# A change to a kernel

A Trainium2 kernel in raw Bass. Each change is traced through the code before it is run; then its result is given, and at the end why.

## The inputs

From the reference program:

~~~python
D_MODEL = 1024
BATCH = 1
SEQ = 512
DEPTH = 1
HG_HEADS = 8
HG_DK = 128
HG_DV = 128
HG_CHUNK = 64
RET_HEADS = 4
RET_DK = 256
RET_DV = 512
RET_CHUNK = 128
ROPE_BASE = 10000.0
PEER_HEADS = 8
PEER_NKEYS = 128
PEER_N_EXPERTS = PEER_NKEYS * PEER_NKEYS
PEER_QDIM = 256
PEER_HALF = PEER_QDIM // 2
PEER_TOPK = 16
PEER_BLOCK = 128
NORM_EPS = 1e-6
IN_SIZES = (HG_HEADS * HG_DK, HG_HEADS * HG_DK, HG_HEADS * HG_DV, HG_HEADS * HG_DV,
            RET_HEADS * RET_DK, RET_HEADS * RET_DK, RET_HEADS * RET_DV, RET_HEADS * RET_DV,
            D_MODEL, D_MODEL)
IN_WIDTH = (2 * HG_HEADS * HG_DK + 2 * HG_HEADS * HG_DV + 2 * RET_HEADS * RET_DK
            + 2 * RET_HEADS * RET_DV + 2 * D_MODEL)
CHUNK = 64
Q_BLOCK = 128
MIX = D_MODEL
W_LRU = MIX // 2
LRU_BLOCKS = 8
LRU_BW = W_LRU // LRU_BLOCKS
LRU_C = 8.0
CONV_A = 4
SB_HEADS = 4
SB_DH = MIX // 4 // SB_HEADS
SB_W = SB_HEADS * SB_DH
DF_HEADS = 4
DF_DV = MIX // 4 // DF_HEADS
DF_DQK = DF_DV // 2
CONV_FF = 3
def setup_inputs(seed=0):
    out = dict(first_inputs(seed))
    for name, value in second_inputs(seed + 1).items():
        if name != "x":
            out[name + "_2"] = value
    return out
def setup_inputs(seed=0):
    import zlib
    import numpy as np
    out = dict(_drawn_inputs(seed))
    spreads = {}
    factors = {'hg_norm_w': 3.133,
     'norm1_g_2': 3.236,
     'conv_a_b_2': 8.264,
     'b_rgate_2': 35.489,
     'b_igate_2': 33.208,
     'lam_k1_2': 8.0,
     'subln_g_2': 28.252,
     'norm2_g_2': 11.278,
     'conv_ff_b_2': 23.251,
     'final_g_2': 22.973}
    for name, (base, spread) in spreads.items():
        noise = np.random.default_rng([zlib.crc32(name.encode()), seed]).standard_normal(out[name].shape)
        drawn = base * np.exp(spread * noise) if base else spread * noise
        out[name] = __import__('jax').numpy.asarray(drawn.astype(out[name].dtype))
    for name, factor in factors.items():
        out[name] = (out[name] * factor).astype(out[name].dtype)
    return out
~~~

## The kernel

This version passes the check below. Parts that the changes do not touch are left out, as marked.

~~~python
import numpy as np
import concourse.bass as bass
from concourse import mybir
F32 = mybir.dt.float32
F32R = mybir.dt.float32r
U32 = mybir.dt.uint32
ACT = mybir.ActivationFunctionType
ALU = mybir.AluOpType
AX = mybir.AxisListType
P = 128
D = 1024
T = 512
KT = D // P
TT = T // P
EPS = 1e-6
HG_HEADS, HG_DK = 8, 128
RET_HEADS, RET_DK, RET_DV = 4, 256, 512
PEER_HEADS, TOPK, NKEYS = 8, 16, 128
CHOICES = PEER_HEADS * TOPK
# ... lines 20 to 31 stand in the diff
FF = 2816
FF_TILES = FF // P
LAM_INIT = 0.8 - 0.6 * float(np.exp(-0.3 * 0))
LEVELS = [0, 64, 32, 16, 8, 4, 2, 1]
# ... lines 36 to 44 left out
TAB = {}
# ... lines 46 to 51 left out
STREAM = (("hf", 8), ("hq", 8), ("hi", 8), ("rqk", 16), ("rv", 16), ("gates", 16), ("hg", 8), ("w_hg", 8),
          ("rg", 16), ("w_ret", 16), ("w_out", 8), ("peer_q", 16), ("experts", 256),
          ("in_2", 12), ("values_2", 4), ("late_2", 4), ("out_2", 8), ("up", 44), ("down", 22))
N_STREAM = sum(n for _, n in STREAM)
RAW = 4
class Count:
    def __init__(self, eng, passed):
        self.eng, self.passed, self.base, self.loops = eng, passed, {}, []
    def alone(self):
        if self.loops:
            self.eng.sem_inc(self.passed, 1)
    def due(self, sem, n=1, back=0):
        self.base[sem.name] = self.base.get(sem.name, 0) + n
        value = least = self.base[sem.name] - back
        for reg, deltas, first in self.loops:
            step = deltas.get(sem.name, 0)
            if step:
                value = value + reg * step
                least += step * first
        assert least >= 0 or isinstance(value, int), sem.name
        return max(value, 0) if isinstance(value, int) else value
    def once(self, body, *args):
        before = dict(self.base)
        body(*args)
        self.delta = {s: v - before.get(s, 0) for s, v in self.base.items() if v != before.get(s, 0)}
    def loop(self, first, end, body):
        start, delta = dict(self.base), self.delta
        self.alone()
        self.base = {s: v - first * delta.get(s, 0) for s, v in start.items()}
        with self.eng.Fori(first, end) as i:
            self.loops.append((i, delta, first))
            body(i)
            self.loops.pop()
        self.base = {s: v + (end - first) * delta.get(s, 0) for s, v in start.items()}
    def repeat(self, n, body):
        self.once(body, 0)
        if n > 1:
            self.loop(1, n, body)
def build(nc, x, weights, vectors, tables, keys, lru_gates, out):
    top = nc.sbuf_base + (-nc.sbuf_base) % 64
    limit = nc.sbuf_usable_end
    def place(name, shape, at, dtype=F32):
        size = int(np.prod(shape[1:])) * 4
        assert top + at + size <= limit, (name, top + at + size, limit)
        return nc.alloc_sbuf_tensor_at(name, shape, dtype, offset=top + at)
    KB = 1024
    w_raw = place("w_raw", [P, RAW, 1024], 0)
    w_hi = place("w_hi", [P, 2, 1024], 16 * KB, F32R)
    w_lo = place("w_lo", [P, 2, 1024], 24 * KB, F32R)
    h_hi = place("h_hi", [P, KT, T], 32 * KB, F32R)
    h_lo = place("h_lo", [P, KT, T], 48 * KB, F32R)
    X0 = 64 * KB
    resid = place("resid", [P, KT, T], X0)
    SMALL = 80 * KB
    rstd = place("rstd", [P, T], SMALL)
    sq = place("sq", [P, 2, T], SMALL + 2 * KB)
    tmp = place("tmp", [P, 2, T], SMALL + 6 * KB)
    normed_x = place("normed_x", [P, 4, T], SMALL + 2 * KB)
    ones = place("ones", [P, P], SMALL + 10 * KB)
    eps = place("eps", [P, 1], SMALL + 10 * KB + 512)
# ... lines 112 to 115 left out
    A0 = TAB0 + 4 * TAB["cos"][0]
# ... lines 117 to 119 left out
    def t_(name):
        return tab[:, TAB[name][0]:TAB[name][0] + TAB[name][1]]
# ... lines 122 to 137 left out
    lev_e, lev_z = tmp, sq
    rv = place("ret_v_then_o", [P, TT, RET_HEADS * RET_DV], A0 + 48 * KB)
# ... lines 140 to 145 left out
    decay = place("decay", [P, RET_HEADS, T], X0 + 8 * KB)
    oh_hi = place("o_hg_hi", [P, 8, T], W0, F32R)
    oh_lo = place("o_hg_lo", [P, 8, T], X0, F32R)
    ga = place("gate_a", [P, 8, T], A0 + 16 * KB)
# ... lines 150 to 156 stand in the diff
    peer_q = place("peer_q", [P, 16, T], A0 + 64 * KB)
    stage = place("gate_stage", [P, NKEYS, STAGED_TOKENS], A0 + 64 * KB)
    cand = place("cand", [P, PEER_HEADS, CANDS], SMALL + 2 * KB)
    place_f = place("place_f", [P, 4, CHOICES], SMALL + 6 * KB)
    low_f = place("low_f", [P, CHOICES], SMALL + 8 * KB)
    pick = place("pick", [P, CHOICES, TOPK], SMALL + 2 * KB)
    S1 = A0 + 96 * KB
# ... lines 164 to 168 left out
    place_u = place("place_u", [P, 4, CHOICES], S1, U32)
    row_f = place("row_f", [P, 2, CHOICES], S1 + 4 * KB)
    chosen = place("chosen", [P, 3, CHOICES], S1 + 5 * KB)
# ... lines 172 to 180 stand in the diff
    mix_lo = place("mix_lo", [P, 8, T], A0 + 56 * KB, F32R)
    B0 = A0 + 72 * KB
    lru_w = place("lru_w", [P, 8, P], B0)
    lru = [place(f"lru{n}", [P, T], B0 + (4 + 2 * n) * KB) for n in range(6)]
    sbw = place("sb_w", [P, TT, T], A0)
    sbz = [place("sb_z0", [P, TT, T], A0 + 8 * KB), place("sb_z1", [P, TT, T], B0 + 8 * KB)]
# ... lines 187 to 194 left out
    ff_hi = place("ff_hi", [P, FF_TILES, T], A0, F32R)
    ff_lo = place("ff_lo", [P, FF_TILES, T], A0 + 44 * KB, F32R)
    conv = place("conv", [P, 2, T], A0 + 88 * KB)
    act_g = place("act_g", [P, 2, T], A0 + 92 * KB)
# ... lines 199 to 209 stand in the diff
        "consts_in", "x_in", "masks_in", "cs_in", "keys_in", "lru_in"))
    distance_in, gates_out, out_done = (sem(n) for n in (
        "distance_in", "gates_out", "out_done"))
# ... lines 213 to 220 stand in the diff
        "sb_z_done", "sb_tail_done", "sb_o_done", "df_s_done", "df_pt_done", "df_o_done"))
    acc_read_act, acc_read_dve, tok_read = (sem(n) for n in (
        "acc_read_act", "acc_read_dve", "tok_read"))
    act_step, sq_done, root_done, bounds_exp, logf_done, head_ready = (sem(n) for n in (
        "act_step", "sq_done", "root_done", "bounds_exp", "logf_done", "head_ready"))
    far_q_exp, lev_exp, att_far, o_read, rvh_ready, ret_o_read = (sem(n) for n in (
        "far_q_exp", "lev_exp", "att_far", "o_read", "rvh_ready", "ret_o_read"))
    score_read, scores_copied, best_exp, gate_read, ew_hi_ready, lam_exp = (sem(n) for n in (
        "score_read", "scores_copied", "best_exp", "gate_read", "ew_hi_ready", "lam_exp"))
    lam_ready, lru_gate_read, lru_decays, lru_root, lru_gelu, sb_ln = (sem(n) for n in (
        "lam_ready", "lru_gate_read", "lru_decays", "lru_root", "lru_gelu", "sb_ln"))
    sb_exp, df_exp, df_pt_read, df_o_read = (sem(n) for n in (
# ... lines 233 to 237 left out
    halves_done, norm_scaled = sem("halves_done"), sem("norm_scaled")
# ... lines 239 to 241 left out
    hot_ready, weighted, ew_ready, x_added, resid_ready, lam_abs = (sem(n) for n in (
# ... lines 243 to 249 left out
    START, at = {}, 0
    for name, n in STREAM:
        START[name] = at
        at += n
    START["end"] = at
    ACT_READ, at = {}, 0
    for name, n in (("hf", 8), ("hq", 8), ("rqk", 16), ("gates", 16), ("hg", 8), ("rg", 16),
                    ("peer_q", 16), ("experts", NKEYS), ("in_2", 12), ("late_2", 4)):
        ACT_READ[name] = at
        at += n
    def one(t, i):
        return t[:, bass.ds(i, 1), :].rearrange("p a n -> p (a n)")
    def score_bank(tt, n):
        return bank[2 + n] if tt % 2 else bank[(6 + n) % 8]
    def f32(t):
        return t.bitcast(F32)
# ... lines 266 to 268 left out
    def _(sp):
        c = Count(sp, sp_passed)
        for n in range(4):
            sp.dma_start(resid[:, 2 * n:2 * n + 2, :], x[:, 2 * n:2 * n + 2, :]).then_inc(x_part[n], 16)
        sp.dma_start(vec[:], vectors).then_inc(consts_in, 16)
        sp.dma_start(tab[:], tables[:, 0:TAB["cos"][0]]).then_inc(consts_in, 16)
        sp.dma_start(masks[:].rearrange("p l n -> p (l n)"), tables[:, TAB["levels"][0]:TAB["levels"][0] + len(LEVELS) * P]).then_inc(masks_in, 16)
        sp.dma_start(scan_keep[:], tables[:, TAB["scan_keep"][0]:TAB["scan_keep"][0] + T]).then_inc(masks_in, 16)
        def load(i, slot):
            sp.wait_ge(split_done, c.due(split_done, 1, back=RAW))
            sp.dma_start(w_raw[:, slot, :], weights[bass.ds(i, 1), :, :].rearrange("a p n -> (a p) n")).then_inc(raw_loaded[slot], 16)
        def load_run(first, n):
            def four(i):
                for s in range(RAW):
# ... lines 283 to 321 stand in the diff
            load(N_STREAM - rest % RAW + s, s)
        for k in range(0, KT, 2):
            sp.wait_ge(final_done, c.due(final_done, 2))
            sp.dma_start(out[:, k:k + 2, :], final[:, k:k + 2, :]).then_inc(out_done, 16)
        sp.wait_ge(out_done, 16 * KT // 2)
    @block.gpsimd
    def _(pool):
        c = Count(pool, pool_passed)
        one_col = ones[:, 0:1]
        pool.wait_ge(ones_set, c.due(ones_set))
        def split(slot):
            pair = slot % 2
            pool.wait_ge(raw_loaded[slot], c.due(raw_loaded[slot], 16))
            pool.wait_ge(tile_done, c.due(tile_done, 1, back=2))
            nc.gpsimd.tensor_tensor(w_hi[:, pair, :], w_raw[:, slot, :], one_col.to_broadcast((P, 1024)), ALU.mult).then_inc(hi_split, 1)
            pool.wait_ge(hi_split, c.due(hi_split))
            nc.gpsimd.tensor_tensor(w_lo[:, pair, :], w_raw[:, slot, :], f32(w_hi[:, pair, :]), ALU.subtract).then_inc(split_done, 1)
            pool.wait_ge(split_done, c.due(split_done))
        def four(i):
# ... lines 341 to 370 stand in the diff
        mm = nc.tensor.matmul
        def settle():
            pe.wait_ge(acc_read_act, c.due(acc_read_act, 0))
            pe.wait_ge(acc_read_dve, c.due(acc_read_dve, 0))
            pe.wait_ge(tok_read, c.due(tok_read, 0))
        def three(out_, hi, lo, rhs_hi, rhs_lo, first, last):
            mm(out_, hi, rhs_hi, start=first, stop=False)
            mm(out_, hi, rhs_lo, start=False, stop=False)
            return mm(out_, lo, rhs_hi, start=False, stop=last)
        def tile_fm(p, rhs_hi, rhs_lo, acc, first=True, last=True):
            pe.wait_ge(split_done, c.due(split_done))
            for k in range(KT):
                col = slice(k * P, (k + 1) * P)
                ins = three(acc, w_hi[:, p, col], w_lo[:, p, col], rhs_hi[:, k, :], rhs_lo[:, k, :],
                            first and k == 0, last and k == KT - 1)
            ins.then_inc(tile_done, 1)
        def tiles_fm(n, rhs_hi, rhs_lo, read):
            def two(i):
                for p in range(2):
                    pe.wait_ge(read, c.due(read, 1, back=2))
                    tile_fm(p, rhs_hi, rhs_lo, bank[p][:])
            c.repeat(n // 2, two)
# ... lines 393 to 395 left out
        def first_two(rhs_hi, rhs_lo, read, ready):
            settle()
            pe.wait_ge(read, c.due(read, 2, back=2))
            pe.wait_ge(split_done, c.due(split_done, 2))
            for k in range(KT):
                ready(k)
                col = slice(k * P, (k + 1) * P)
                for p in range(2):
                    ins = three(bank[p][:], w_hi[:, p, col], w_lo[:, p, col], rhs_hi[:, k, :], rhs_lo[:, k, :], k == 0, k == KT - 1)
                    if k == KT - 1:
                        ins.then_inc(tile_done, 1)
        def h_part(k):
            pe.wait_ge(h_ready, c.due(h_ready))
# ... lines 409 to 417 stand in the diff
                pe.wait_ge(acc_read_dve, c.due(acc_read_dve, 1, back=2))
                tile_fm(n % 2, rhs_hi, rhs_lo, bank[n % 2][:])
                square_sum(n - 2)
            square_sum(KT - 2)
            square_sum(KT - 1)
        def group_tm(between=None):
            for j in range(4):
                if between and j == 2:
                    between()
                pe.wait_ge(split_done, c.due(split_done))
                for k2 in range(2):
                    k = 2 * j + k2
                    col = slice(k2 * 512, k2 * 512 + 512)
                    for tt in range(TT):
                        tok = slice(tt * P, tt * P + P)
# ... lines 433 to 435 left out
                        mm(o, h_hi[:, k, tok], w_hi[:, j % 2, col], start=k == 0, stop=False)
                        mm(o, h_hi[:, k, tok], w_lo[:, j % 2, col], start=False, stop=False)
                        ins = mm(o, h_lo[:, k, tok], w_hi[:, j % 2, col], start=False, stop=k == KT - 1)
                ins.then_inc(tile_done, 1)
# ... lines 440 to 448 stand in the diff
        dense_tm(2)
        settle()
        def tile_part(p, acc, part):
            if part == 0:
                pe.wait_ge(acc_read_act, c.due(acc_read_act, 1, back=2))
                pe.wait_ge(split_done, c.due(split_done))
            for k in (2 * part, 2 * part + 1):
                col = slice(k * P, (k + 1) * P)
                ins = three(acc, w_hi[:, p, col], w_lo[:, p, col], h_hi[:, k, :], h_lo[:, k, :], k == 0, k == KT - 1)
            if part == 3:
                ins.then_inc(tile_done, 1)
        def hgrn_head(i, p):
            def level(lhs, rhs, l):
                pe.wait_ge(lev_read, c.due(lev_read, 1, back=2))
                for j in range(TT):
                    tok = slice(j * P, j * P + P)
                    if l == 0:
                        ins = mm(bank[2][:, tok], lhs[:, tok], rhs[:, tok], start=j == 0, stop=j == TT - 1)
                    else:
                        w = LEVELS[l]
                        right = rhs[:, tok].rearrange("p (b n) -> p b n", n=2 * w)[:, :, w:2 * w]
                        ins = mm(bank[2 + l % 2][:, j * (P // 2):(j + 1) * (P // 2)], lhs[:, tok], right, start=j == 0, stop=j == TT - 1)
# ... lines 471 to 486 left out
            for j in range(TT):
                ins = mm(bank[6][:, j * P:T], head_v[p][:, j, :], att[:, j * 640:j * 640 + T - j * P], start=j == 0, stop=j == TT - 1)
# ... lines 489 to 494 left out
        def values(g):
            def sums():
                for p in range(2):
                    pe.wait_ge(sq_done, c.due(sq_done))
                    mm(bank[6 + p][:], ones[:], sq[:, p, :], start=True, stop=True).then_inc(sq_used, 1)
            group_tm(sums)
        c.repeat(RET_HEADS, values)
        settle()
        def ret_head(i):
# ... lines 504 to 513 left out
            for m in range(4):
                pe.wait_ge(ret_o_read, c.due(ret_o_read, 1, back=2))
                for j in range(TT):
                    ins = mm(bank[4 + m % 2][:, j * P:T], rvh[:, j, m * P:m * P + P], ratt[:, j * 512:j * 512 + T - j * P],
# ... lines 518 to 538 left out
        residual_fm(h_hi, h_lo, h_part)
        fresh_fm(16, acc_read_act)
        settle()
        pe.wait_ge(keys_in, c.due(keys_in, 16))
        for tt in range(TT):
            pe.wait_ge(score_read, c.due(score_read, 4, back=8))
            for n in range(16):
                ins = mm(score_bank(tt, n // 4)[:, n % 4 * P:n % 4 * P + P], peer_q[:, n, tt * P:tt * P + P], sub_keys[:, n, :],
                         start=n % 4 == 0, stop=n % 4 == 3)
            ins.then_inc(score_done, 1)
        pe.wait_ge(score_read, c.due(score_read, 0, back=4))
        def turn():
            pe.wait_ge(chosen_done, c.due(chosen_done))
# ... lines 552 to 608 stand in the diff
        def lru_gate(n):
            pe.wait_ge(conv_done, c.due(conv_done))
            pe.wait_ge(lru_gate_read, c.due(lru_gate_read, 2, back=2))
            mm(bank[6][:], lru_w[:, n, :], lru[n % 2][:], start=True, stop=True)
            mm(bank[7][:], lru_w[:, 4 + n, :], lru[n % 2][:], start=True, stop=True).then_inc(lru_gate_done, 1)
        for n in range(2):
            lru_gate(n)
            tiles_fm(2, h_hi, h_lo, acc_read_act)
# ... lines 617 to 630 left out
        def sb_tails(h):
            pe.wait_ge(sb_sp_ready, c.due(sb_sp_ready, TT))
            for j in range(TT):
                pe.wait_ge(sb_tail_read, c.due(sb_tail_read, 1, back=2))
                acc = bank[j % 2]
                for j2 in range(j, TT):
                    ins = mm(acc[:, (j2 - j) * P:T - j * P], t_("later") if j2 == j else ones[:], sbw[:, j2, 0:T - j2 * P],
                             start=j2 == j, stop=j2 == TT - 1)
                ins.then_inc(sb_tail_done, 1)
        def sb_out(h):
# ... lines 641 to 643 left out
            for j in range(TT):
                ins = mm(bank[6][head_row(h), j * P:T], val2[:, j, h * 64:h * 64 + 64], sbw[:, j, 0:T - j * P],
# ... lines 646 to 707 left out
        def down(i, first, last):
            for p in range(2):
                pe.wait_ge(split_done, c.due(split_done))
                for n in range(KT):
                    col = slice(n * P, n * P + P)
                    ins = three(bank[n][:], w_hi[:, p, col], w_lo[:, p, col], one(ff_hi, i * 2 + p), one(ff_lo, i * 2 + p),
# ... lines 714 to 722 left out
    def _(act):
        c = Count(act, act_passed)
        fn = nc.scalar.activation
        def fn_at(*args, **kw):
            c.alone()
            return fn(*args, **kw)
        def evac(n, where, func=ACT.Copy, scale=1.0, first=0):
            def two(i):
                for p in range(2):
                    act.wait_ge(tile_done, c.due(tile_done))
                    fn_at(one(where, i * 2 + (first + p)), bank[p][:], func, scale=scale).then_inc(acc_read_act, 1)
            c.repeat(n // 2, two)
        def evac_tm(groups, where):
            def group(g):
                act.wait_ge(tile_done, c.due(tile_done, 4))
                for tt in range(TT):
# ... lines 739 to 745 stand in the diff
                    act.wait_ge(each, c.due(each))
                elif k % 2 == 0:
                    act.wait_ge(x_part[k // 2], 16)
                act.wait_ge(sq_used, c.due(sq_used, 1, back=2))
# ... lines 750 to 756 stand in the diff
                fn(h_hi[:, k, :], normed_x[:, k % 4, :], ACT.Copy).then_inc(norm_hi, 1)
        act.wait_ge(eps_set, c.due(eps_set))
        norm(None)
        norm_parts()
        act.wait_ge(bounds_shifted, c.due(bounds_shifted))
        fn(tiny[:, 0:16], tiny[:, 0:16], ACT.Exp).then_inc(bounds_exp, 1)
        act.wait_ge(bounds_exp, c.due(bounds_exp))
        evac(8, hk, ACT.Sigmoid)
        evac(2, hq_, ACT.Copy, HG_DK ** -0.5)
        act.wait_ge(f_done, c.due(f_done))
        fn(hb[:], hb[:], ACT.Ln).then_inc(logf_done, 1)
        evac(6, hq_, ACT.Copy, HG_DK ** -0.5, first=2)
# ... lines 769 to 780 left out
        def hgrn_head(i, p, last=False):
# ... lines 782 to 800 left out
        def hgrn_heads(i, last=False):
# ... lines 802 to 814 left out
        def values(g):
            for p in range(2):
                fn_at(sq[:, p, :], one(hq_, g * 2 + p), ACT.Square).then_inc(sq_done, 1)
            for p in range(2):
                act.wait_ge(sq_used, c.due(sq_used))
                act.wait_ge(normed, c.due(normed, 1, back=2))
                fn(tmp[:, p, :], bank[6 + p][:], ACT.Sqrt, scale=1.0 / 128, bias=eps[:]).then_inc(root_done, 1)
            act.wait_ge(tile_done, c.due(tile_done, 4))
            for tt in range(TT):
                fn_at(rv[:, tt, bass.ds(g * 512, 512)], bank[2 + tt][:], ACT.Copy).then_inc(tok_read, 1)
# ... lines 825 to 866 left out
        act.wait_ge(tile_done, c.due(tile_done, 16))
        act.dma_start(resid[:], x).then_inc(x_in, 16)
        act.wait_ge(acc_read_dve, c.due(acc_read_dve, 16))
        norm(acc_read_dve)
        act.wait_ge(tile_done, c.due(tile_done, 8))
        norm_parts()
        evac(16, peer_q)
        for tt in range(TT):
            act.wait_ge(score_done, c.due(score_done))
            for n in range(4):
                fn(scores[:, tt, n * 4:n * 4 + 4, :].rearrange("p a n -> p (a n)"), score_bank(tt, n)[:], ACT.Copy).then_inc(score_read, 1)
# ... lines 878 to 946 stand in the diff
        fn(tiny[:, 0:4], tiny[:, 4:8], ACT.Exp).then_inc(lam_exp, 1)
        act.wait_ge(lam_exp, c.due(lam_exp))
        act.wait_ge(softplus_done, c.due(softplus_done))
        fn(tiny[:, 58:60], tiny[:, 56:58], ACT.Exp).then_inc(lam_ready, 1)
        act.wait_ge(lam_ready, c.due(lam_ready))
        evac(8, in2)
        act.wait_ge(acc_read_act, ACT_READ["in_2"] + 8)
        for n in range(LRU_TILES):
            fn(in2[:, 4 + n, :], in2[:, 4 + n, :], ACT.Gelu_apprx_tanh).then_inc(lru_gelu, 1)
# ... lines 956 to 1049 left out
    def _(dve):
        c = Count(dve, dve_passed)
        ve = nc.vector
        tt_ = ve.tensor_tensor
# ... lines 1054 to 1162 left out
        def hgrn_head(i, p, last=False):
# ... lines 1164 to 1179 left out
        def hgrn_heads(i, last=False):
# ... lines 1181 to 1200 left out
        def ret_head(i, last=False):
# ... lines 1202 to 1233 left out
        c.base[acc_read_act.name] = ACT_READ["hg"]
# ... lines 1235 to 1242 left out
        c.base[tile_done.name] = START["w_hg"]
# ... lines 1244 to 1250 left out
        for half in range(2):
# ... lines 1252 to 1259 left out
        c.base[tile_done.name] = START["w_ret"]
# ... lines 1261 to 1349 left out
        def one_hots(lot):
            def batches(i):
                for p in range(HOTS):
                    dve.wait_ge(batch_done, c.due(batch_done, 1, back=HOTS))
                    at = bass.ds((lot % LOTS) * STAGED_TOKENS + (i * HOTS + p) * TOKENS_PER_BATCH, TOKENS_PER_BATCH)
                    big = (P, TOKENS_PER_BATCH, NKEYS)
                    for key, hot in ((1, hot2), (0, hot1)) if p < HOTS - 1 else ((0, hot1),):
                        tt_(hot[:, p], chosen_t[:, key, at].unsqueeze(2).to_broadcast(big),
                            t_("iota128").unsqueeze(1).to_broadcast(big), ALU.is_equal).then_inc(hot_ready, 1)
# ... lines 1359 to 1361 left out
        for lot in range(TT * LOTS):
            tt = lot // LOTS
            if lot % LOTS == 0:
                dve.wait_ge(turned, c.due(turned))
                if tt:
                    dve.wait_ge(hot_gated, c.due(hot_gated, P // TOKENS_PER_BATCH))
                    dve.wait_ge(last_hot, c.due(last_hot, P // TOKENS_PER_BATCH // HOTS))
                else:
                    dve.wait_ge(score_read, c.due(score_read, 0) + 4 * (TT - 1))
                ve.tensor_copy(chosen_t[:], bank[6][:, 0:3 * P].rearrange("p (a n) -> p a n", n=P)).then_inc(choices_here, 1)
                dve.wait_ge(choices_here, c.due(choices_here))
            one_hots(lot)
            if tt + 1 < TT:
                if lot % LOTS == 0:
# ... lines 1376 to 1420 stand in the diff
        dve.wait_ge(resid_ready, c.due(resid_ready, KT))
        normed_pair("norm1")
        lam, u, z, z2, s = v("lam", 0, 4), tiny[:, 0:4], tiny[:, 4:8], tiny[:, 8:12], tiny[:, 12:16]
# ... lines 1424 to 1428 left out
        ts(z2, u, 2.0, None, ALU.add).then_inc(dve_step, 1)
# ... lines 1430 to 1458 left out
        c.base[acc_read_act.name] = ACT_READ["in_2"]
# ... lines 1460 to 1592 left out
        c.base[tile_done.name] = START["out_2"]
# ... lines 1594 to 1637 left out
    half = RET_DK // 2
# ... lines 1639 to 1667 left out
    at = np.cumsum([0, 1024, 1024, 1024, 1024, 1024, 1024, 2048, 2048, 1024, 1024])
    hq, hf, hi, hg, rq, rk, rv, rg, gate_a, gate_b = (w_in[:, at[n]:at[n + 1]] for n in range(10))
    w2 = a["w_in_2"][0]
    at = np.cumsum([0, 512, 512, 256, 256, 256, 256, 256, 256])
    xa, ya, sq, sk, sv, dq, dk, dv = (w2[:, at[n]:at[n + 1]] for n in range(8))
# ... lines 1673 to 1675 left out
    experts = np.concatenate([u_tiles, v_tiles], axis=1).reshape(-1, P, 1024)
# ... lines 1677 to 1694 left out
        np.broadcast_to(lam_qk, (P, 128))], axis=1)
# ... lines 1696 to 1716 left out
~~~

## The check

Each version is built for the chip and then run in the instruction-level simulator with its race detector on. The run must end, and the outputs must be finite and agree with the reference within bounds. A version can fail by a data race, a semaphore race, a deadlock, NaN or inf, wrong values, a read of memory that it has not written, or a refusal by the build. The simulator fills memory that was never written with NaN and refuses most reads of bytes that still belong to an earlier tile.

## Change 1, to the kernel above

~~~diff
--- before.py
+++ after.py
@@ -20,12 +20,14 @@
 FULL_ROWS, SHORT = 4, 4
 CANDS = FULL_ROWS * TOPK + (TOPK - FULL_ROWS) * SHORT
 GROUP = 32
-FIRST_KEYS = (8, 4, 4, 2, 4, 2, 2, 2)
+LEAD_TILES = 12
+LOT_TILES = (4, 4, 4, 4, 4, 4, 2, 2)
 TOKENS_PER_BATCH = 4
 HOTS = 4
 STAGED_TOKENS = 64
 LOTS = P // STAGED_TOKENS
 LOT_BATCHES = STAGED_TOKENS // TOKENS_PER_BATCH
+KEY_SLOTS = 4
 LRU_TILES = 4
 SB_HEADS, SB_DH = 4, 64
 DF_HEADS, DF_DV, DF_DQK = 4, 64, 32
@@ -150,7 +152,7 @@
     gb = place("gate_b", [P, 8, T], A0 + 32 * KB)
     or_hi = place("o_ret_hi", [P, 16, T], W0, F32R)
     or_lo = [place("o_ret_lo0", [P, 8, T], X0, F32R), place("o_ret_lo1", [P, 8, T], A0, F32R)]
-    expert_w = place("expert_w", [P, GROUP, T], A0)
+    act_out_s = place("act_out_stage", [P, 2, T], A0)
     scores = place("scores", [P, TT, 16, NKEYS], A0 + 24 * KB)
     sub_keys = place("sub_keys", [P, 16, NKEYS], A0 + 56 * KB)
     hot1 = place("hot1", [P, HOTS, TOKENS_PER_BATCH, NKEYS], A0 + 56 * KB)
@@ -172,9 +174,11 @@
     denom = place("denom", [P, 2, PEER_HEADS], S1 + 6 * KB + 512)
     chosen_t = place("chosen_t", [P, 3, P], S1 + 6 * KB + 576)
     hot2 = place("hot2", [P, HOTS, TOKENS_PER_BATCH, NKEYS], S1 + 8 * KB + 64)
-    g_in = place("gates_in", [P, 4, T], A0 + 64 * KB)
-    ew_hi = place("ew_hi", [P, 2, T], A0 + 72 * KB, F32R)
-    ew_lo = place("ew_lo", [P, 2, T], A0 + 76 * KB, F32R)
+    act_in = place("acts_in", [P, KEY_SLOTS, T], A0 + 8 * KB)
+    g_in = place("gates_in", [P, KEY_SLOTS, T], A0 + 24 * KB)
+    expert_w = place("expert_w", [P, KEY_SLOTS, T], A0 + 32 * KB)
+    ew_hi = place("ew_hi", [P, KEY_SLOTS, T], A0 + 64 * KB, F32R)
+    ew_lo = place("ew_lo", [P, KEY_SLOTS, T], A0 + 72 * KB, F32R)
     in2 = place("in2", [P, 16, T], A0)
     val2 = place("val2", [P, TT, 512], A0 + 32 * KB)
     mix_hi = place("mix_hi", [P, 8, T], A0 + 40 * KB, F32R)
@@ -199,11 +203,14 @@
     final = place("final", [P, KT, T], A0)
     bank = [nc.alloc_psum_tensor(f"bank{n}", [P, T], F32) for n in range(8)]
     gates = nc.dram_tensor("gates", (T // STAGED_TOKENS, NKEYS, NKEYS, STAGED_TOKENS), F32, kind="Internal").ap()
+    acts = nc.dram_tensor("acts", (NKEYS, P, T), F32, kind="Internal").ap()
     def sem(name):
         return nc.alloc_semaphore(name)
     raw_loaded = [sem(f"raw_loaded{n}") for n in range(RAW)]
     x_part = [sem(f"x_part{n}") for n in range(4)]
-    gate_in = [sem(f"gate_in{n}") for n in range(4)]
+    gate_in = [sem(f"gate_in{n}") for n in range(KEY_SLOTS)]
+    act_landed = [sem(f"act_landed{n}") for n in range(KEY_SLOTS)]
+    act_spilled = [sem(f"act_spilled{n}") for n in range(2)]
     sp_passed, pool_passed, pe_passed, act_passed, dve_passed = (sem(n) for n in (
         "sp_passed", "pool_passed", "pe_passed", "act_passed", "dve_passed"))
     consts_in, x_in, masks_in, cs_in, keys_in, lru_in = (sem(n) for n in (
@@ -213,8 +220,8 @@
     hi_split, split_done, hot_gated = (sem(n) for n in (
         "hi_split", "split_done", "hot_gated"))
     choices_here, hot_distance, last_hot = (sem(n) for n in ("choices_here", "hot_distance", "last_hot"))
-    tile_done, pair_used, sq_used, lev_done, far_done, o_done = (sem(n) for n in (
-        "tile_done", "pair_used", "sq_used", "lev_done", "far_done", "o_done"))
+    tile_done, sq_used, lev_done, far_done, o_done = (sem(n) for n in (
+        "tile_done", "sq_used", "lev_done", "far_done", "o_done"))
     ret_s_done, ret_o_done, score_done, turned, batch_done, lru_gate_done = (sem(n) for n in (
         "ret_s_done", "ret_o_done", "score_done", "turned", "batch_done", "lru_gate_done"))
     sb_z_done, sb_tail_done, sb_o_done, df_s_done, df_pt_done, df_o_done = (sem(n) for n in (
@@ -283,39 +290,29 @@
                     load(i * RAW + (first + s), s)
             c.repeat(n // RAW, four)
         load_run(0, START["experts"])
-        load_run(START["experts"], GROUP)
-        sp.wait_ge(gates_out, c.due(gates_out, 16 * (T // STAGED_TOKENS)))
-        def load_gates(e, slot):
-            sp.wait_ge(weighted, c.due(weighted, 1, back=4))
+        def first_layer(g):
+            def four(i):
+                for s in range(RAW):
+                    load(g * (2 * GROUP) + (i * RAW + (START["experts"] + s)), s)
+            c.repeat(GROUP // RAW, four)
+        c.repeat(NKEYS // GROUP, first_layer)
+        def load_key(e, slot):
+            sp.wait_ge(weighted, c.due(weighted, 1, back=KEY_SLOTS))
+            sp.dma_start(act_in[:, slot, :], acts[bass.ds(e, 1), :, :].rearrange("a p n -> (a p) n")).then_inc(act_landed[slot], 16)
             sp.dma_start(g_in[:, slot, :].rearrange("p (b t) -> p b t", t=STAGED_TOKENS),
                          gates[:, :, bass.ds(e, 1), :].rearrange("b k a t -> k b (a t)")).then_inc(gate_in[slot], 16)
-        def first_values(i):
-            for s in range(RAW):
-                load_gates(i * (2 * RAW) + s, s)
-            for s in range(RAW // 2):
-                load(START["experts"] + GROUP + i * RAW + s, s)
-            for s in range(RAW):
-                load_gates(i * (2 * RAW) + (RAW + s), s)
-            for s in range(RAW // 2, RAW):
-                load(START["experts"] + GROUP + i * RAW + s, s)
-        c.repeat(GROUP // (2 * RAW), first_values)
-        def more_values(i):
-            for s in range(RAW):
-                load(START["experts"] + GROUP + GROUP // 2 + i * RAW + s, s)
-        c.repeat(GROUP // (2 * RAW), more_values)
-        def group(g):
-            first = START["experts"] + g * (2 * GROUP)
-            def four(i):
-                for s in range(RAW):
-                    load(first + i * RAW + s, s)
-                    load_gates(g * GROUP + i * RAW + s, s)
-            c.repeat(GROUP // RAW, four)
-            def four_values(i):
-                for s in range(RAW):
-                    load(first + GROUP + i * RAW + s, s)
-            c.repeat(GROUP // RAW, four_values)
-        c.once(group, 1)
-        c.loop(2, NKEYS // GROUP, group)
+        sp.wait_ge(gates_out, c.due(gates_out, 16 * (T // STAGED_TOKENS)))
+        for g in range(NKEYS // GROUP):
+            for p in range(2):
+                sp.wait_ge(act_spilled[p], c.due(act_spilled[p], 16 * GROUP // 2))
+            first = START["experts"] + g * (2 * GROUP) + GROUP
+            def two_pairs(i):
+                for q in range(2):
+                    for e in range(2):
+                        load_key(i * 4 + (g * GROUP + q * 2 + e), q * 2 + e)
+                    for half in range(2):
+                        load(i * 2 + (first + half * (GROUP // 2) + q), q * 2 + half)
+            c.repeat(GROUP // 4, two_pairs)
         rest = N_STREAM - START["in_2"]
         load_run(START["in_2"], rest - rest % RAW)
         for s in range(rest % RAW):
@@ -341,30 +338,37 @@
             for s in range(RAW):
                 split(s)
         c.repeat(START["experts"] // RAW, four)
-        def gate_lot(lot):
-            def batches(i):
-                for p in range(HOTS):
-                    pool.wait_ge(hot_ready, c.due(hot_ready, 2 if p < HOTS - 1 else 1))
-                    at = bass.ds((lot % LOTS) * STAGED_TOKENS + (i * HOTS + p) * TOKENS_PER_BATCH, TOKENS_PER_BATCH)
-                    gate = chosen_t[:, 2, at]
-                    nc.gpsimd.tensor_tensor(hot1[:, p], hot1[:, p], gate.unsqueeze(2).to_broadcast((P, TOKENS_PER_BATCH, NKEYS)),
-                                            ALU.mult).then_inc(hot_gated, 1)
-            c.repeat(LOT_BATCHES // HOTS, batches)
-        tile = 0
+        def gate_batches(lot, i):
+            for p in range(HOTS):
+                pool.wait_ge(hot_ready, c.due(hot_ready, 2 if p < HOTS - 1 else 1))
+                at = bass.ds((lot % LOTS) * STAGED_TOKENS + (i * HOTS + p) * TOKENS_PER_BATCH, TOKENS_PER_BATCH)
+                gate = chosen_t[:, 2, at]
+                nc.gpsimd.tensor_tensor(hot1[:, p], hot1[:, p], gate.unsqueeze(2).to_broadcast((P, TOKENS_PER_BATCH, NKEYS)),
+                                        ALU.mult).then_inc(hot_gated, 1)
+        tile = START["experts"]
+        def splits(n):
+            for k in range(n):
+                split((tile + k) % RAW)
+        splits(LEAD_TILES)
+        tile += LEAD_TILES
         for lot in range(TT * LOTS):
-            ahead = sum(FIRST_KEYS[:lot + 1]) + (2 if lot + 1 < TT * LOTS else 0)
-            while tile < ahead:
-                split((START["experts"] + tile) % RAW)
-                tile += 1
-            gate_lot(lot)
-        while tile < GROUP:
-            split((START["experts"] + tile) % RAW)
-            tile += 1
-        rest = N_STREAM - START["experts"] - GROUP
-        assert (START["experts"] + tile) % RAW == 0
-        c.repeat(rest // RAW, four)
-        for s in range(rest % RAW):
-            split(s)
+            if LOT_TILES[lot] % RAW == 0:
+                def mixed(i):
+                    gate_batches(lot, i)
+                    splits(LOT_TILES[lot])
+                c.repeat(LOT_BATCHES // HOTS, mixed)
+                tile += LOT_BATCHES // HOTS * LOT_TILES[lot]
+            else:
+                for i in range(LOT_BATCHES // HOTS):
+                    gate_batches(lot, i)
+                    splits(LOT_TILES[lot])
+                    tile += LOT_TILES[lot]
+        tail = START["experts"] + NKEYS - tile
+        splits(tail)
+        tile += tail
+        assert tile % RAW == 0 and (N_STREAM - tile) // RAW
+        c.repeat((N_STREAM - tile) // RAW, four)
+        splits((N_STREAM - tile) % RAW)
     @block.tensor
     def _(pe):
         c = Count(pe, pe_passed)
@@ -409,9 +413,9 @@
         def fresh_fm(n, read):
             first_two(h_hi, h_lo, read, h_part)
             tiles_fm(n - 2, h_hi, h_lo, read)
-        def square_sum(k):
+        def square_sum(k, at=7):
             pe.wait_ge(sq_done, c.due(sq_done))
-            mm(bank[7][:], ones[:], sq[:, k % 2, :], start=k == 0, stop=k == KT - 1).then_inc(sq_used, 1)
+            mm(bank[at][:], ones[:], sq[:, k % 2, :], start=k == 0, stop=k == KT - 1).then_inc(sq_used, 1)
         def residual_fm(rhs_hi, rhs_lo, ready):
             first_two(rhs_hi, rhs_lo, acc_read_dve, ready)
             for n in range(2, KT):
@@ -440,9 +444,9 @@
         def dense_tm(groups):
             settle()
             c.repeat(groups, lambda g: group_tm())
-        def norm():
+        def norm(at=7):
             for k in range(KT):
-                square_sum(k)
+                square_sum(k, at)
         pe.wait_ge(ones_set, c.due(ones_set))
         norm()
         fresh_fm(16, acc_read_act)
@@ -552,57 +556,49 @@
             for n in range(3):
                 ins = nc.tensor.transpose(bank[6][:, n * P:n * P + P], chosen[:, n, :], t_("identity"))
             ins.then_inc(turned, 1)
-        def gate_lot():
-            def batches(i):
-                for p in range(HOTS):
-                    pe.wait_ge(hot_gated, c.due(hot_gated))
-                    if p == HOTS - 1:
-                        pe.wait_ge(last_hot, c.due(last_hot))
-                    pe.wait_ge(gate_read, c.due(gate_read, 1, back=HOTS))
-                    for t in range(TOKENS_PER_BATCH):
-                        ins = mm(bank[2 + p][:, t * P:t * P + P], hot2[:, p, t, :], hot1[:, p, t, :],
-                                 start=t == 0, stop=t == TOKENS_PER_BATCH - 1)
-                    ins.then_inc(batch_done, 1)
-            c.repeat(LOT_BATCHES // HOTS, batches)
+        def gate_batches():
+            for p in range(HOTS):
+                pe.wait_ge(hot_gated, c.due(hot_gated))
+                if p == HOTS - 1:
+                    pe.wait_ge(last_hot, c.due(last_hot))
+                pe.wait_ge(gate_read, c.due(gate_read, 1, back=HOTS))
+                for t in range(TOKENS_PER_BATCH):
+                    ins = mm(bank[2 + p][:, t * P:t * P + P], hot2[:, p, t, :], hot1[:, p, t, :],
+                             start=t == 0, stop=t == TOKENS_PER_BATCH - 1)
+                ins.then_inc(batch_done, 1)
+        tiles_fm(LEAD_TILES, h_hi, h_lo, acc_read_act)
+        pe.wait_ge(score_read, c.due(score_read, 0))
         for lot in range(TT * LOTS):
-            if FIRST_KEYS[lot]:
-                tiles_fm(FIRST_KEYS[lot], h_hi, h_lo, acc_read_act)
-            if lot == 0:
-                pe.wait_ge(score_read, c.due(score_read, 0))
             if lot % LOTS == 0:
                 turn()
-            gate_lot()
-        tiles_fm(GROUP - sum(FIRST_KEYS), h_hi, h_lo, acc_read_act)
+            def mixed(i):
+                gate_batches()
+                for k in range(LOT_TILES[lot]):
+                    pe.wait_ge(acc_read_act, c.due(acc_read_act, 1, back=2))
+                    tile_fm(k % 2, h_hi, h_lo, bank[k % 2][:])
+            c.repeat(LOT_BATCHES // HOTS, mixed)
+        tiles_fm(NKEYS - LEAD_TILES - LOT_BATCHES // HOTS * sum(LOT_TILES), h_hi, h_lo, acc_read_act)
         pe.wait_ge(gate_read, c.due(gate_read, 0))
-        def expert_values():
-            for half in range(2):
-                banks = bank[half * 4:half * 4 + 4]
-                pe.wait_ge(x_added, c.due(x_added, 4, back=8))
-                def values(i, first, last):
-                    for p in range(2):
-                        pe.wait_ge(split_done, c.due(split_done))
-                        for e in range(2):
+        pe.wait_ge(acc_read_act, c.due(acc_read_act, 0))
+        def second_layer(first, last):
+            for q in range(2):
+                for half in range(2):
+                    pe.wait_ge(split_done, c.due(split_done))
+                    for e in range(2):
+                        if half == 0:
                             pe.wait_ge(ew_ready, c.due(ew_ready))
-                            for m in (2, 3, 0, 1):
-                                if half == 0 and first and p == 0 and e == 0 and m == 0:
-                                    pe.wait_ge(acc_read_act, c.due(acc_read_act, 0))
-                                col = slice(e * 512 + m * P, e * 512 + m * P + P)
-                                ins = three(banks[m][:], w_hi[:, p, col], w_lo[:, p, col], ew_hi[:, e, :], ew_lo[:, e, :],
-                                            first and p == 0 and e == 0, last and p == 1 and e == 1)
-                            ins.then_inc(pair_used if e == 0 else tile_done, 1)
-                n = GROUP // 4
-                c.once(values, 0, True, False)
-                c.loop(1, n - 1, lambda i: values(i, False, False))
-                c.once(values, n - 1, False, True)
-        expert_values()
-        def group(g):
-            pe.wait_ge(x_added, c.due(x_added, 0, back=4))
-            tiles_fm(GROUP, h_hi, h_lo, acc_read_act)
-            expert_values()
-        c.once(group, 1)
-        c.loop(2, NKEYS // GROUP, group)
-        pe.wait_ge(x_added, c.due(x_added, 0))
-        norm()
+                        for m in range(4):
+                            col = slice(e * 512 + m * P, e * 512 + m * P + P)
+                            ins = three(bank[half * 4 + m][:], w_hi[:, half, col], w_lo[:, half, col],
+                                        ew_hi[:, q * 2 + e, :], ew_lo[:, q * 2 + e, :],
+                                        first and q == 0 and e == 0, last and q == 1 and e == 1)
+                    ins.then_inc(tile_done, 1)
+        n = NKEYS // 4
+        c.once(second_layer, True, False)
+        c.loop(1, n - 1, lambda i: second_layer(False, False))
+        c.once(second_layer, False, True)
+        pe.wait_ge(x_added, c.due(x_added))
+        norm(0)
         norm()
         fresh_fm(8, acc_read_act)
         pe.wait_ge(lru_in, c.due(lru_in, 16))
@@ -739,7 +735,7 @@
                     fn_at(where[:, tt, bass.ds(g * 512, 512)], bank[2 + tt][:], ACT.Copy).then_inc(tok_read, 1)
                     act.wait_ge(tok_read, c.due(tok_read))
             c.repeat(groups, group)
-        def norm(each):
+        def norm(each, at=7):
             fn(tiny[:, 63:64], eps[:], ACT.Sqrt).then_inc(act_step, 1)
             for k in range(KT):
                 if each:
@@ -750,7 +746,7 @@
                 fn(sq[:, k % 2, :], resid[:, k, :], ACT.Square).then_inc(sq_done, 1)
             act.wait_ge(sq_used, c.due(sq_used, 0))
             act.wait_ge(act_step, c.due(act_step))
-            fn(rstd[:], bank[7][:], ACT.Sqrt, scale=1.0 / D, bias=eps[:]).then_inc(root_done, 1)
+            fn(rstd[:], bank[at][:], ACT.Sqrt, scale=1.0 / D, bias=eps[:]).then_inc(root_done, 1)
         def norm_parts():
             for k in range(KT):
                 act.wait_ge(norm_scaled, c.due(norm_scaled))
@@ -878,69 +874,67 @@
         def shares():
             act.wait_ge(best_shifted, c.due(best_shifted))
             fn(best_s[:], best_s[:], ACT.Exp).then_inc(best_exp, 1)
-        def staged(lot):
+        def key_act(e, p):
+            act.wait_ge(tile_done, c.due(tile_done))
+            act.wait_ge(act_spilled[p], c.due(act_spilled[p], 16, back=16))
+            fn(act_out_s[:, p, :], bank[p][:], ACT.Gelu_apprx_tanh).then_inc(acc_read_act, 1)
+            act.wait_ge(acc_read_act, c.due(acc_read_act, 0))
+            act.dma_start(acts[bass.ds(e, 1), :, :].rearrange("a p n -> (a p) n"), act_out_s[:, p, :]).then_inc(act_spilled[p], 16)
+        def key_acts(first, n):
+            c.repeat(n // 2, lambda i: [key_act(i * 2 + (first + p), p) for p in range(2)])
+        def gate_batches(lot, i):
+            p = HOTS - 1
+            first = (lot % LOTS) * STAGED_TOKENS + (i * HOTS + p) * TOKENS_PER_BATCH
+            for t in range(TOKENS_PER_BATCH):
+                fn_at(hot2[:, p, t, :], t_("iota128"), ACT.Abs, scale=-1.0,
+                      bias=chosen_t[:, 1, bass.ds(first + t, 1)]).then_inc(hot_distance, 1)
+            act.wait_ge(hot_distance, c.due(hot_distance, TOKENS_PER_BATCH))
+            c.alone()
+            fn_at(hot2[:, p], hot2[:, p], ACT.Relu, scale=-1.0, bias=ones[:, 0:1]).then_inc(last_hot, 1)
+            for p in range(HOTS):
+                act.wait_ge(batch_done, c.due(batch_done))
+                t0 = (i * HOTS + p) * TOKENS_PER_BATCH
+                fn_at(stage[:, :, bass.ds(t0, TOKENS_PER_BATCH)].rearrange("p k t -> p t k"),
+                      bank[2 + p][:].rearrange("p (t k) -> p t k", k=NKEYS), ACT.Copy).then_inc(gate_read, 1)
+        act.wait_ge(halves_done, c.due(halves_done, 2))
+        key_acts(0, LEAD_TILES // 2)
+        shares()
+        key_acts(LEAD_TILES // 2, LEAD_TILES // 2)
+        key = LEAD_TILES
+        for lot in range(TT * LOTS):
+            n = LOT_TILES[lot]
             act.wait_ge(gates_out, c.due(gates_out, 16, back=16))
             if lot % LOTS == 0:
                 act.wait_ge(choices_here, c.due(choices_here))
-            def batches(i):
-                p = HOTS - 1
-                first = (lot % LOTS) * STAGED_TOKENS + (i * HOTS + p) * TOKENS_PER_BATCH
-                for t in range(TOKENS_PER_BATCH):
-                    fn_at(hot2[:, p, t, :], t_("iota128"), ACT.Abs, scale=-1.0,
-                          bias=chosen_t[:, 1, bass.ds(first + t, 1)]).then_inc(hot_distance, 1)
-                act.wait_ge(hot_distance, c.due(hot_distance, TOKENS_PER_BATCH))
-                c.alone()
-                fn_at(hot2[:, p], hot2[:, p], ACT.Relu, scale=-1.0, bias=ones[:, 0:1]).then_inc(last_hot, 1)
-                for p in range(HOTS):
-                    act.wait_ge(batch_done, c.due(batch_done))
-                    t0 = (i * HOTS + p) * TOKENS_PER_BATCH
-                    fn_at(stage[:, :, bass.ds(t0, TOKENS_PER_BATCH)].rearrange("p k t -> p t k"),
-                          bank[2 + p][:].rearrange("p (t k) -> p t k", k=NKEYS), ACT.Copy).then_inc(gate_read, 1)
-            c.repeat(LOT_BATCHES // HOTS, batches)
-            act.wait_ge(gate_read, c.due(gate_read, LOT_BATCHES))
-            act.dma_start(gates[lot:lot + 1, :, :, :].rearrange("b k a t -> k (b a t)"),
-                          stage[:].rearrange("p a t -> p (a t)")).then_inc(gates_out, 16)
-        tile = 0
-        for lot in range(TT * LOTS):
-            n = FIRST_KEYS[lot]
-            if lot % LOTS == 0:
-                act.wait_ge(halves_done, c.due(halves_done, 2))
-                early = n // 4 * 2
-                if early:
-                    evac(early, expert_w, ACT.Gelu_apprx_tanh, first=tile)
-                shares()
-                evac(n - early, expert_w, ACT.Gelu_apprx_tanh, first=tile + early)
-            elif n:
-                evac(n, expert_w, ACT.Gelu_apprx_tanh, first=tile)
-            tile += n
-            staged(lot)
-        evac(GROUP - tile, expert_w, ACT.Gelu_apprx_tanh, first=tile)
+            def mixed(i, last=False):
+                gate_batches(lot, i)
+                if last:
+                    act.wait_ge(gate_read, c.due(gate_read, 0))
+                    act.dma_start(gates[lot:lot + 1, :, :, :].rearrange("b k a t -> k (b a t)"),
+                                  stage[:].rearrange("p a t -> p (a t)")).then_inc(gates_out, 16)
+                    if lot % LOTS == LOTS - 1 and lot + 1 < TT * LOTS:
+                        act.wait_ge(halves_done, c.due(halves_done, 2))
+                        shares()
+                for k in range(n):
+                    key_act(i * n + (key + k), k % 2)
+            its = LOT_BATCHES // HOTS
+            c.once(mixed, 0)
+            c.loop(1, its - 1, mixed)
+            c.once(mixed, its - 1, True)
+            key += its * n
+        key_acts(key, NKEYS - key)
+        def second_layer(i):
+            for q in range(2):
+                act.wait_ge(tile_done, c.due(tile_done, 2, back=4))
+                for e in range(2):
+                    act.wait_ge(weighted, c.due(weighted))
+                    fn(ew_hi[:, q * 2 + e, :], expert_w[:, q * 2 + e, :], ACT.Copy).then_inc(ew_hi_ready, 1)
         act.wait_ge(gates_out, c.due(gates_out, 0))
-        def expert_values():
-            for half in range(2):
-                def values(i):
-                    if half == 0:
-                        act.wait_ge(weighted, c.due(weighted, 4))
-                    for p in range(2):
-                        for e in range(2):
-                            if e == 0:
-                                act.wait_ge(pair_used, c.due(pair_used, 1, back=1))
-                            else:
-                                act.wait_ge(tile_done, c.due(tile_done, 1, back=1))
-                            fn_at(ew_hi[:, e, :], one(expert_w, i * 4 + p * 2 + e), ACT.Copy).then_inc(ew_hi_ready, 1)
-                c.repeat(GROUP // 4, values)
-            act.wait_ge(ew_ready, c.due(ew_ready, 2 * GROUP))
-        expert_values()
-        def group(g):
-            evac(GROUP, expert_w, ACT.Gelu_apprx_tanh)
-            expert_values()
-        c.once(group, 1)
-        c.loop(2, NKEYS // GROUP, group)
+        c.repeat(NKEYS // 4, second_layer)
         act.wait_ge(tile_done, c.due(tile_done, 0))
         act.dma_start(lru_w[:], lru_gates).then_inc(lru_in, 16)
         act.dma_start(distance[:], tables[:, TAB["distance"][0]:TAB["distance"][0] + T]).then_inc(distance_in, 16)
-        act.wait_ge(x_added, c.due(x_added, KT * (NKEYS // GROUP - 1)))
-        norm(x_added)
+        norm(x_added, 0)
         norm(resid_ready)
         norm_parts()
         act.wait_ge(lam_abs, c.due(lam_abs))
@@ -1376,45 +1370,22 @@
                     choose_halves(tt + 1)
                 else:
                     choose(tt + 1)
-        c.base[acc_read_act.name] = ACT_READ["experts"]
-        c.base[tile_done.name] = START["experts"]
-        def weigh(i):
-            for s in range(4):
-                dve.wait_ge(acc_read_act, c.due(acc_read_act))
+        def second_layer(i):
+            dve.wait_ge(ew_ready, c.due(ew_ready, 0))
+            for s in range(KEY_SLOTS):
+                dve.wait_ge(act_landed[s], c.due(act_landed[s], 16))
                 dve.wait_ge(gate_in[s], c.due(gate_in[s], 16))
-                e = one(expert_w, i * 4 + s)
-                tt_(e, e, g_in[:, s, :], ALU.mult).then_inc(weighted, 1)
-        def low_parts(i):
-            for e in range(4):
+                tt_(expert_w[:, s, :], act_in[:, s, :], g_in[:, s, :], ALU.mult).then_inc(weighted, 1)
+            dve.wait_ge(weighted, c.due(weighted, 0))
+            for s in range(KEY_SLOTS):
                 dve.wait_ge(ew_hi_ready, c.due(ew_hi_ready))
-                tt_(ew_lo[:, e % 2, :], one(expert_w, i * 4 + e), f32(ew_hi[:, e % 2, :]), ALU.subtract).then_inc(ew_ready, 1)
-        def add_values(half):
-            dve.wait_ge(tile_done, c.due(tile_done, GROUP // 2))
-            for m in range(4):
-                r = resid[:, half * 4 + m, :]
-                tt_(r, r, bank[half * 4 + m][:], ALU.add).then_inc(x_added, 1)
-        dve.wait_ge(tile_done, c.due(tile_done, GROUP))
-        def weigh_and_split(i):
-            weigh(i)
-            dve.wait_ge(weighted, c.due(weighted, 4))
-            low_parts(i)
-        def second_half():
-            c.once(low_parts, 0)
-            add_values(0)
-            c.once(low_parts, 1)
-            c.loop(2, GROUP // 4, low_parts)
-            add_values(1)
-        c.repeat(GROUP // 4, weigh_and_split)
-        second_half()
-        def group(g):
-            c.repeat(GROUP // 4, weigh)
-            dve.wait_ge(weighted, c.due(weighted, GROUP))
-            dve.wait_ge(tile_done, c.due(tile_done, GROUP))
-            c.repeat(GROUP // 4, low_parts)
-            second_half()
-        c.once(group, 1)
-        c.loop(2, NKEYS // GROUP, group)
-        dve.wait_ge(x_added, c.due(x_added, 8 * (NKEYS // GROUP)))
+                tt_(ew_lo[:, s, :], expert_w[:, s, :], f32(ew_hi[:, s, :]), ALU.subtract).then_inc(ew_ready, 1)
+        c.repeat(NKEYS // KEY_SLOTS, second_layer)
+        c.base[tile_done.name] = START["in_2"]
+        dve.wait_ge(tile_done, c.due(tile_done, 0))
+        for k in range(KT):
+            tt_(resid[:, k, :], resid[:, k, :], bank[k][:], ALU.add).then_inc(x_added, 1)
+        dve.wait_ge(x_added, c.due(x_added, 0))
         inverse_root()
         for k in range(KT):
             stt(resid[:, k, :], resid[:, k, :], v("final", k), rstd[:], ALU.mult, ALU.mult).then_inc(resid_ready, 1)
~~~

### Trace

1. The diff in order.
 - Constants: `FIRST_KEYS` goes; `LEAD_TILES`, `LOT_TILES` and `KEY_SLOTS` arrive.
 - Buffers: `act_out_s` is at A0 (4 KB), `act_in` at A0+8 KB, `g_in` at A0+24 KB, `expert_w` at A0+32 KB, `ew_hi` at A0+64 KB and `ew_lo` at A0+72 KB (8 KB each).
 - New DRAM tensor `acts`; new semaphores `act_landed` and `act_spilled`; `pair_used` goes.
 - SP: all 128 first-layer tiles are loaded first, then key pairs with two value tiles each.
 - Pool: splits are mixed with gate batches.
 - PE: the same mix; then the second layer on banks 0 to 7; `norm(0)` uses bank 0.
 - Act: `key_act` spills to `acts`; `gate_batches`, `mixed`, `second_layer`.
 - DVE: `second_layer`, then one addition into `resid`.

2. Tile counts. The streams before experts sum to 8+8+8+16+16+16+8+8+16+16+8+16 = 144, a multiple of 4. `sum(LOT_TILES)` is 28, times 4 trips gives 112; 12 + 112 = 124, so the tail is 4. Pool ends the first layer at tile 144+128 = 272, a multiple of 4. PE's tail is also 4, and Act's `NKEYS - key` is 128-124 = 4. The counts agree.

3. Value tile indices. SP loads `i * 2 + (first + half * (GROUP // 2) + q)` into slot `q * 2 + half`. For g=0, i=0 the offsets within the value tiles are 0, 16, 1, 17. Trip i=3 gives 6, 22, 7, 23; i=7 gives 14, 30, 15, 31. Keys for i=3 are 12 to 15 in slots 0 to 3. The old code paired tile i*2+p with keys i*4+p*2+e in both halves, which is the same map. Pool puts slot%2 = half into `w_hi`, and PE reads `w_hi[:, half, col]`. This agrees.

4. Can `load_key` overwrite a slot in use? `c.due(weighted, 1, back=KEY_SLOTS)` for key 4 gives 5-4 = 1, so key 0 has been multiplied. Key 127 gives 124. Both inputs of that slot have then been consumed.

5. Can `ew_hi` be overwritten while PE reads it? Act waits `c.due(tile_done, 2, back=4)`. Turn 2 has base S+6, less 4 = S+2, so both tiles of turn 0 are done, and turn 2 reuses slots 0 and 1. `ew_lo` follows `ew_hi_ready` of the same slot, so it inherits that order. Closed.

6. How does `due` account for an engine's own increments? The method does `self.base[sem.name] = self.base.get(sem.name, 0) + n`. Nothing else in the class adds to the base except loop arithmetic on deltas made by `due`. A `then_inc` is therefore not counted. The passing code bears this out: `act.wait_ge(tok_read, c.due(tok_read))` advances by 1 after one copy, and the removed `c.due(gate_read, LOT_BATCHES)` advanced by 16 after 16 copies. Act's later wait on `acc_read_act` is written as the constant `ACT_READ["in_2"] + 8`.

7. DVE waits of the n=0 kind. `dve.wait_ge(weighted, c.due(weighted, 0))` does not include the four new products. Is `expert_w` then read too early by the `ew_lo` subtraction? Each subtraction first waits `ew_hi_ready`, incremented by Act only after `act.wait_ge(weighted, c.due(weighted))` for that slot. The order passes through Act, so this one closes. The `c.due(ew_ready, 0)` wait guards only an overwrite of `expert_w` after DVE's own read and Act's read; Act's read is behind `ew_hi_ready`. Nothing further is needed for the finding below.

8. `dve.wait_ge(x_added, c.due(x_added, 0))` is also weak. The readers that follow are the `stt` calls on `resid`, behind `inverse_root()`, whose body is left out. Act's `norm(x_added, 0)` waits for each of the eight additions before its squares and increments `root_done` afterwards. Whether `inverse_root()` waits on that is in an unprinted line, so no finding rests here.

9. Now `key_act`, where the reader is a DMA:
`fn(act_out_s[:, p, :], bank[p][:], ACT.Gelu_apprx_tanh).then_inc(acc_read_act, 1)`
`act.wait_ge(acc_read_act, c.due(acc_read_act, 0))`
`act.dma_start(acts[...], act_out_s[:, p, :]).then_inc(act_spilled[p], 16)`.
Does the wait cover the activation just issued? With B as Act's base on entry, key 0 waits for B, key 1 for B, key 64 for B and key 127 for B. The `once` delta for this semaphore is 0, so the loop adds no register term. The semaphore itself should have to reach ACT_READ["experts"]+1 = 88+1 = 89 for key 0 (8+8+16+16+8+16+16 = 88) and 216 for key 127.

10. Could an unprinted line set B so that the waits work? One constant cannot track 128 growing targets. B at or below 88 is satisfied before the first activation finishes. B = 89 would guard key 0 only. B above 89 would hold Act at key 0 for ever, since its own later activations are behind the wait. The printed Act lines never advance this base; `evac` increments `acc_read_act` without `due`, so B stays 0 unless a left-out line touches it.

11. Does anything else order the DMA behind the activation? The preceding waits, `tile_done` and `act_spilled[p]` (for the k-th key on p, 16(k-1)), both come before the activation. The Trainium skill, in "PSUM — Partial Sum Buffer", says the sequencer waits only for prior instructions to be dispatched, not completed. Its DMA page says a semaphore wait for a DMA happens on the issuing sequencer before dispatch. So being next on Act's queue gives no order: the DMA can read `act_out_s` while the Gelu is writing it, or before. For key 0 the bytes at A0 may still be older data. That is an unordered write and read of SBUF.

12. The same form recurs in `mixed(..., last=True)`: `act.wait_ge(gate_read, c.due(gate_read, 0))` before the `stage` DMA. Act's base for `gate_read` no longer gains 16 per lot, so the last copies into `stage` are not waited for either. The loss of the old `LOT_BATCHES` count is a second race of the same kind, met later.

13. Remaining handshakes. SP waits 256 on each `act_spilled[p]` per group; key parity equals p, since `key` and n are even, so 16 spills on each side cover 32 keys. Act allows one DMA in flight per semaphore, so increments do not mix. PE's `c.due(x_added)` waits for 1 only, but `norm(0)` writes just bank 0, whose reader is the first addition. No cycle is seen: the first layer needs nothing from the second.

14. Weighing. The `act_out_s` spill is met first, at key 0, and does not depend on schedule, because no semaphore edge exists between activation and DMA. The `stage` DMA is the second fault. Wrong values could follow, but the race detector should meet the unordered access first. The forecast is a data race.

Verdict before the run: it fails with a data race (chance of passing: 5 in 100).

### Result

The version failed with a data race.

~~~text
RaceCondition: Single-core race (core 0)
READ(act_out_stage_96) without proper synchronization with prior op WRITE(act_out_stage_96) which is Activation instruction #387, but this READ is only synchronized with Activation instructions through #382. The current op is SDMA packets on HWDGE queue of Activation (qActDynamicHW) engines 0,1,2,3,4,5,6,7,8,9,10,11,12,13,14,15 (#4 on engine 0).
Prior Instruction I-10087 : ACT Activation wait:S[act_spilled0]>=0 out=[dt.float32@act_out_stage_96_set:[[1024, 128], [1, 512]]] in=[dt.float32@bank0_set:[[512, 128], [1, 512]], 0, 1, 0] func=ActivationFunctionType.Gelu_apprx_tanh  update:S[acc_read_act]++1
Current Instruction I-10089 : ACT DMACopy wait:S[acc_read_act]>=0 out=[dt.float32@acts_set:[[512, 128], [1, 512]]] in=[dt.float32@act_out_stage_96_set:[[1024, 128], [1, 512]]] queue=qActDynamicHW mode=Copy oob_is_err=True cce_op=AluOpType.bypass single_packet=False ant_dge_precooked=True  update:S[act_spilled0]+=16
~~~

## Trying a fix

Steps 9 to 11 found it: #387 writes `act_out_stage_96`, but I-10089 waits for `acc_read_act` >= 0. A repair needs a base of `ACT_READ["experts"]` and one count per key. The same slip holds for `gate_read`, and in DVE's `ew_ready`, `weighted` and `x_added` waits.

~~~diff
--- before.py
+++ after.py
@@ -879,5 +879,5 @@
             act.wait_ge(act_spilled[p], c.due(act_spilled[p], 16, back=16))
             fn(act_out_s[:, p, :], bank[p][:], ACT.Gelu_apprx_tanh).then_inc(acc_read_act, 1)
-            act.wait_ge(acc_read_act, c.due(acc_read_act, 0))
+            act.wait_ge(acc_read_act, c.due(acc_read_act))
             act.dma_start(acts[bass.ds(e, 1), :, :].rearrange("a p n -> (a p) n"), act_out_s[:, p, :]).then_inc(act_spilled[p], 16)
         def key_acts(first, n):
@@ -898,4 +898,5 @@
                       bank[2 + p][:].rearrange("p (t k) -> p t k", k=NKEYS), ACT.Copy).then_inc(gate_read, 1)
         act.wait_ge(halves_done, c.due(halves_done, 2))
+        c.base[acc_read_act.name] = ACT_READ["experts"]
         key_acts(0, LEAD_TILES // 2)
         shares()
@@ -910,5 +911,5 @@
                 gate_batches(lot, i)
                 if last:
-                    act.wait_ge(gate_read, c.due(gate_read, 0))
+                    act.wait_ge(gate_read, c.due(gate_read, LOT_BATCHES))
                     act.dma_start(gates[lot:lot + 1, :, :, :].rearrange("b k a t -> k (b a t)"),
                                   stage[:].rearrange("p a t -> p (a t)")).then_inc(gates_out, 16)
@@ -1372,10 +1373,10 @@
                     choose(tt + 1)
         def second_layer(i):
-            dve.wait_ge(ew_ready, c.due(ew_ready, 0))
+            dve.wait_ge(ew_ready, c.due(ew_ready, KEY_SLOTS, back=KEY_SLOTS))
             for s in range(KEY_SLOTS):
                 dve.wait_ge(act_landed[s], c.due(act_landed[s], 16))
                 dve.wait_ge(gate_in[s], c.due(gate_in[s], 16))
                 tt_(expert_w[:, s, :], act_in[:, s, :], g_in[:, s, :], ALU.mult).then_inc(weighted, 1)
-            dve.wait_ge(weighted, c.due(weighted, 0))
+            dve.wait_ge(weighted, c.due(weighted, KEY_SLOTS))
             for s in range(KEY_SLOTS):
                 dve.wait_ge(ew_hi_ready, c.due(ew_hi_ready))
@@ -1386,5 +1387,5 @@
         for k in range(KT):
             tt_(resid[:, k, :], resid[:, k, :], bank[k][:], ALU.add).then_inc(x_added, 1)
-        dve.wait_ge(x_added, c.due(x_added, 0))
+        dve.wait_ge(x_added, c.due(x_added, KT))
         inverse_root()
         for k in range(KT):
~~~

Key 0 now waits for 89 and key 127 for 216, each reached by the activation just issued. The `stage` DMA waits for 16 more copies per lot, at most 128. DVE waits for 4 products per turn, for the 4 subtractions of the turn before, and for 8 additions at the end. None of these counts exceeds what has been issued, so no deadlock is expected. The remaining risk is a second race in left-out lines or between reused buffers. Chance of passing: 77 in 100.

The patched version passed the check.

With the counted waits the check met no race and no deadlock, and the outputs agreed with the reference; the patched version was not run on a chip. The patch cures the fault and keeps the change. The `gate_read` line and the three changed DVE lines were not tested alone. Step 7 had already closed the `weighted` order, so that wait may add more order than needed.

## Why change 1 failed

A DMA that reads what an activation of its issuing engine wrote needs a wait that cannot pass before that activation's increment, or an explicit drain between the two; its place on the issuing queue is no substitute. The rule rests on the race message and on the Trainium skill's page "PSUM — Partial Sum Buffer", by which the sequencer waits for dispatch, not completion.

A chip would be exposed too: the DMA may copy bytes that the Gelu has not yet written. No run shows how often it would. The kernel before the change kept the Gelu outputs in `expert_w` and had no DMA that read them.

The trace in hindsight. Steps 9 to 11 decided it, and they hold. Step 10 left the base open to unprinted lines; the wait in the message settles it at 0.

Step 12's second fault, in the wait before the `stage` DMA, was not reached by the failing run. The patched version mends it with `LOT_BATCHES`, and no run shows it alone.

Step 8 rested on the left-out `inverse_root()`. It stays unsettled, since the patched version waits for all `KT` additions. Step 13's "No cycle is seen" was not tested by the failing run, which stopped at the first spill; the patched version ran to its end.

To carry over. When a change adds a DMA that reads what a compute instruction of the issuing engine just wrote, compute the number in the wait between them for the first trip, and check that the counter helper advances and starts from the semaphore's real value. Here a `due` with n=0 on a base never set gave a wait for 0.
